# A change to a kernel

A Trainium2 kernel in raw Bass. Each change is traced through the code before it is run; then its result is given, and at the end why.

## The inputs

From the reference program:

~~~python
D_MODEL = 1024
BATCH = 1
SEQ = 512
DEPTH = 2
MIX_WIDTH = D_MODEL
MLA_WIDTH = D_MODEL // 2
SGU_WIDTH = D_MODEL // 4
POOL_WIDTH = D_MODEL // 4
MLA_HEADS = 4
V_HEAD = MLA_WIDTH // MLA_HEADS
QK_NOPE = 64
QK_ROPE = 32
QK_HEAD = QK_NOPE + QK_ROPE
Q_LORA = D_MODEL // 4
KV_LORA = D_MODEL // 8
ROPE_THETA = 10000.0
Q_BLOCK = 128
SGU_HEADS = 4
SGU_HEAD_DIM = SGU_WIDTH // SGU_HEADS
CHUNK = 128
POOL_WINDOWS = (2, 4, 8, 16)
POOL_GROUPS = len(POOL_WINDOWS)
POOL_GROUP_DIM = POOL_WIDTH // POOL_GROUPS
IN_WIDTH = Q_LORA + KV_LORA + QK_ROPE + 2 * SGU_WIDTH + POOL_WIDTH
FFN_HIDDEN = -(-8 * D_MODEL // (3 * 256)) * 256
EPS = 1e-6
N_MIXERS = 3
PLE_DIM = 256
D_FF = 4 * D_MODEL
RMS_EPS = 1e-6
SC_WIDTH = 3
ATTN_HEAD_DIM = 128
ATTN_HEADS_PER_GROUP = D_MODEL // ATTN_HEAD_DIM
DILATED_PATTERNS = ((128, 1), (512, 4), (2048, 16))
N_ATTN_GROUPS = len(DILATED_PATTERNS)
ROPE_THETA_2 = 500000.0
ROPE_DIM = ATTN_HEAD_DIM // 4
D_RNN = 1280
N_LRU_BLOCKS = 10
def setup_inputs(seed=0):
    out = dict(first_inputs(seed))
    for name, value in second_inputs(seed + 1).items():
        if name != "x":
            out[name + "_2"] = value
    return out
def setup_inputs(seed=0):
    import zlib
    import numpy as np
    out = dict(_drawn_inputs(seed))
    spreads = {}
    factors = {'g_mix_norm': 3.517,
     'g_q_lat': 8.0,
     'g_kv_lat': 4.245,
     'g_q_head': 7.304,
     'g_k_head': 7.752,
     'g_sgu_v': 46.781,
     'b_spatial': 34.461,
     'g_out_mla': 19.668,
     'g_out_sgu': 25.855,
     'g_out_pool': 30.512,
     'g_ffn_norm': 6.238,
     'norm_ple_2': 64.0,
     'norm_mix_2': 8.0,
     'norm_mlp_2': 8.0,
     'attn_w_qkv_2': 8.0,
     'attn_w_o_2': 8.0,
     'ple_w_gate_2': 3.58}
    for name, (base, spread) in spreads.items():
        noise = np.random.default_rng([zlib.crc32(name.encode()), seed]).standard_normal(out[name].shape)
        drawn = base * np.exp(spread * noise) if base else spread * noise
        out[name] = __import__('jax').numpy.asarray(drawn.astype(out[name].dtype))
    for name, factor in factors.items():
        out[name] = (out[name] * factor).astype(out[name].dtype)
    return out
~~~

## The kernel

This version passes the check below. Parts that the changes do not touch are left out, as marked.

~~~python
import math
from contextlib import ExitStack, contextmanager
import numpy as np
import concourse.bass as bass
from concourse import mybir
F32 = mybir.dt.float32
F32R = mybir.dt.float32r
BF16 = mybir.dt.bfloat16
I32 = mybir.dt.int32
ACT = mybir.ActivationFunctionType
ALU = mybir.AluOpType
P = 128
# ... lines 13 to 15 left out
Q_LORA, KV_LORA, ROPE = 256, 128, 32
NOPE, QK_HEAD, V_HEAD, HEADS = 64, 96, 128, 4
# ... lines 18 to 23 left out
BLOCKS = 16
SLAB = BLOCKS * P
EPS = 1e-6
MASKED = -1e30
TOK = T // P
LOW_PIECES = 4
HALF = T // 2
LAST_TILES = [(m, slice(0, T), m) for m in range(6)] + \
    [(m, slice(h * HALF, (h + 1) * HALF), (6 if h == 0 else 0) + m - 6) for h in range(2) for m in (6, 7)]
# ... lines 33 to 37 left out
COLUMN_AT = {name: sum(n for _, n in COLUMNS[:i]) for i, (name, _) in enumerate(COLUMNS)}
N_COLUMNS = sum(n for _, n in COLUMNS)
# ... lines 40 to 52 left out
class Phase:
    def __init__(self, kind, layer, gain, before):
        self.kind, self.layer = kind, layer
        self.gain = COLUMN_AT[gain] + layer * DT
        self.slab = before.slab + KINDS[before.kind]["slabs"] if before else 0
# ... lines 58 to 72 left out
PIECED = 3
# ... lines 74 to 76 left out
PAIR_AT = (0, 512, 1024, 1408, PROBS)
EXCHANGE = 384
CEILING = 80.0
def tile_columns(n):
    at = 256 * n if n <= 4 else 1152 + 256 * (n - 5)
    return at, P if n == 4 else 2 * P
def tile_slot(n):
    return n % 4, n // 4
def split_base_mix(p):
    return SPLITS_MIX * p.layer
def split_base_ple(p):
    return 2 * SPLITS_MIX + (2 + LATE_HEADS) * p.layer
def split_base_attn():
    return 2 * SPLITS_MIX + 2
def two_pi_parts():
    parts, rest = [], 2 * math.pi
    for _ in range(3):
# ... lines 94 to 102 left out
        self.eng, self.sem, self.count, self.extra = eng, sem, 0, 0
# ... lines 104 to 114 left out
def build(nc, a):
    ctx = ExitStack()
    with ctx:
        def sb(name, shape, dt=F32, stack=ctx):
            return stack.enter_context(nc.sbuf_tensor(name, shape, dt))
        def sem(name):
            return ctx.enter_context(nc.semaphore(name))
# ... lines 122 to 128 left out
        stage = sb("w_stage", [P, 2, SLAB])
        wh = sb("w_high", [P, 2, SLAB], F32R)
        wl = sb("w_low", [P, 2, SLAB], F32R)
# ... lines 132 to 134 left out
        ones = sb("ones", [P, P])
# ... lines 136 to 192 left out
        mix_high = [mha[:, k, :] for k in range(HEADS)] + [mhb[:, k, :] for k in range(4)]
        mix_low = [mla_[:, k, :] for k in range(HEADS)] + [mlb[:, k, :] for k in range(4)]
# ... lines 195 to 207 left out
        RSH = 7
        repeated = {2: W[:, RSH, :], 3: pa[:, 0:T], 4: W[:, RSH, :]}
        ps = ctx.enter_context(nc.psum_tensor("psum", [P, 8, T], F32))
        stage_landed = [sem("stage_landed0"), sem("stage_landed1")]
        high_written = sem("high_written")
        slab_split = sem("slab_split")
        slab_done = sem("slab_done")
        tile_done = sem("tile_done")
        drained = [sem(f"drained{b}") for b in range(8)]
        const_landed = sem("const_landed")
        ident_landed = sem("ident_landed")
        positions_landed = sem("positions_landed")
# ... lines 220 to 225 stand in the diff
        halves_set = sem("halves_set")
        x_scaled = sem("x_scaled")
        x_low = sem("x_low")
        x_updated = sem("x_updated")
        x_summed = sem("x_summed")
        gate_scaled = sem("gate_scaled")
        squares_ready = sem("squares_ready")
        squares_added = sem("squares_added")
        summed = sem("summed")
        rstd_ready = sem("rstd_ready")
        act_fn = sem("act_fn")
        product_ready = sem("product_ready")
# ... lines 238 to 299 left out
        def gcol(c, rows=P):
            return cols[0:rows, c:c + 1]
        def tile_end(ph, j):
            slab, tile = ph
            return (tile_done, tile + j // 2 + 1) if j % 2 == 0 else (slab_done, slab + j // 2 + 1)
        def out_run(p):
            return p.slab + KINDS[p.kind]["slabs"] - 4, p.tile + KINDS[p.kind]["tiles"] - 4
        def last_results(p):
# ... lines 308 to 310 left out
            return [(tile_done, t + m + 1) for m in range(DT - 1)] + [(slab_done, s)]
        def turned_count(p, r):
            return p.drain[6 + r % 2] + (5 if r % 2 == 0 else 3) + r // 2 + 1
        def x_ready(p, before, m):
            if before is None:
                return (x_landed[m], 16)
            if before.kind == "ple":
                return (x_updated, DT * before.layer + m + 1)
# ... lines 319 to 340 left out
        def _(sp):
            def piece(n, q):
                part = slice(q * SLAB // LOW_PIECES, (q + 1) * SLAB // LOW_PIECES)
                sp.dma_start(stage[:, n % 2, part], a["wstream"][n][:, part]).then_inc(piece_landed[n][q], 16)
            sp.dma_start(cols[:], a["cols"]).then_inc(const_landed, 16)
            for q in range(LOW_PIECES):
# ... lines 347 to 349 left out
            for q in range(LOW_PIECES):
                piece(1, q)
            sp.wait_ge(slab_split, 1)
            for q in range(LOW_PIECES):
# ... lines 354 to 358 left out
            sp.wait_ge(slab_split, 2)
            sp.dma_start(stage[:, 1, :], a["wstream"][3]).then_inc(stage_landed[1], 16)
# ... lines 361 to 363 left out
            with sp.Fori(2, N_SLABS // 2) as i:
                for s in range(2):
                    sp.wait_ge(slab_split, i * 2 + (s - 1))
                    sp.dma_start(stage[:, s, :], a["wstream"][bass.ds(i * 2 + s, 1)].rearrange("a p c -> (a p) c")) \
                        .then_inc(stage_landed[s], 16)
            for h in range(2):
                part = slice(h * HALF, (h + 1) * HALF)
# ... lines 371 to 375 left out
        def _(pool):
            pool.memset(ones[:], 1.0).then_inc(ones_set, 1)
# ... lines 378 to 385 left out
            def split_pieces(n):
                s = n % 2
                for q in range(LOW_PIECES):
                    part = slice(q * SLAB // LOW_PIECES, (q + 1) * SLAB // LOW_PIECES)
                    pool.wait_ge(piece_landed[n][q], 16)
                    pool.nop(nofuse=True)
                    pool.tensor_scalar(wh[:, s, part], stage[:, s, part], 1.0, 1.0, ALU.mult, ALU.mult).then_inc(piece_high, 1)
                    pool.wait_ge(piece_high, LOW_PIECES * n + q + 1)
                    pool.tensor_tensor(wl[:, s, part], stage[:, s, part], wh[:, s, part].bitcast(F32), ALU.subtract) \
                        .then_inc(piece_split, 1)
                pool.wait_ge(piece_split, LOW_PIECES * (n + 1))
                pool.sem_inc(slab_split, 1)
            def split(s, landed, n):
                pool.wait_ge(stage_landed[s], landed)
                pool.nop(nofuse=True)
                for q in range(LOW_PIECES):
                    part = slice(q * SLAB // LOW_PIECES, (q + 1) * SLAB // LOW_PIECES)
                    last = pool.tensor_scalar(wh[:, s, part], stage[:, s, part], 1.0, 1.0, ALU.mult, ALU.mult)
                last.then_inc(high_written, 1)
                pool.wait_ge(high_written, n)
                for q in range(LOW_PIECES):
                    part = slice(q * SLAB // LOW_PIECES, (q + 1) * SLAB // LOW_PIECES)
                    last = pool.tensor_tensor(wl[:, s, part], stage[:, s, part], wh[:, s, part].bitcast(F32), ALU.subtract)
                last.then_inc(slab_split, 1)
            def one(n):
                at_least(pool, slab_done, n - 1)
                if n < PIECED:
                    split_pieces(n)
                else:
                    split(n % 2, 16 * (n // 2 - 1 + n % 2), n + 1 - PIECED)
            def split_run(a, b):
# ... lines 417 to 428 stand in the diff
                for f in range(2):
                    chain(pool.memset(pin[:, f, 0:16], 0.0))
                    n = T + 16
                    pool.wait_ge(drained[2 + f], p.drain[2 + f] + 3)
                    chain(tt(pa[:, 1:n], pin[:, f, 1:n], pin[:, f, 0:n - 1], ALU.add))
                    if f == 0:
                        chain(tt(pb[64:P, 16:n], pa[64:P, 16:n], pa[64:P, 14:n - 2], ALU.add))
                    else:
                        chain(tt(pb[:, 3:n], pa[:, 3:n], pa[:, 1:n - 2], ALU.add))
                        chain(tt(pa[:, 7:n], pb[:, 7:n], pb[:, 3:n - 4], ALU.add))
                        chain(tt(pb[64:P, 16:n], pa[64:P, 16:n], pa[64:P, 8:n - 8], ALU.add))
                    chain(tt(pa[64:P, 16:n], pb[64:P, 16:n], inv[64:P, f, :], ALU.mult))
                    chain(tt(pa[0:64, 16:n], pa[0:64, 16:n], inv[0:64, f, :], ALU.mult))
                    tt(pin[:, f, 16:], pa[:, 16:n], pin[:, f, 16:], ALU.subtract).then_inc(pool_ready, 1)
                    pool.wait_ge(pool_ready, 2 * p.layer + f + 1)
            def pieces(n, highs, lows):
                s = n % 2
                for q in highs:
                    part = slice(q * SLAB // LOW_PIECES, (q + 1) * SLAB // LOW_PIECES)
                    if q == 0:
                        pool.wait_ge(slab_done, n - 1)
                        pool.wait_ge(stage_landed[s], 16 * (n // 2 - 1 + n % 2))
                        pool.nop(nofuse=True)
                    ins = pool.tensor_scalar(wh[:, s, part], stage[:, s, part], 1.0, 1.0, ALU.mult, ALU.mult)
                    if q == LOW_PIECES - 1:
                        ins.then_inc(high_written, 1)
                for q in lows:
                    part = slice(q * SLAB // LOW_PIECES, (q + 1) * SLAB // LOW_PIECES)
                    if q == 0:
                        pool.wait_ge(high_written, n + 1 - PIECED)
                    ins = pool.tensor_tensor(wl[:, s, part], stage[:, s, part], wh[:, s, part].bitcast(F32), ALU.subtract)
                    if q == LOW_PIECES - 1:
                        ins.then_inc(slab_split, 1)
            def scale_head(H):
                pool.wait_ge(factors_made, H + 1)
                for n in range(2, TILES):
                    at, w = tile_columns(n)
                    a, set_ = tile_slot(n)
                    tile = probs[:, H % 2, at:at + w]
                    pool.tensor_scalar(tile, tile, fac[:, H % 2, 3, a, set_:set_ + 1], None, ALU.mult).then_inc(tile_scaled, 1)
            def split_head(p, h):
                if h == 0:
                    pool.wait_ge(slab_done, p.slab + 36)
# ... lines 472 to 474 left out
                pool.tensor_tensor(o2l[:, h, :], o2[:, h, :], o2h[:, h, :].bitcast(F32), ALU.subtract).then_inc(early_split, 1)
# ... lines 476 to 479 left out
                    if batch == 0:
                        pieces(late, *((range(4), ()), ((), (0, 1)), ((), (2, 3)), ((), ()))[j])
                    else:
                        for h in ((0, 1), (2, 3), (4,), (5,))[j]:
                            split_head(p, h)
                if batch == 1:
                    pieces(late, range(4), range(4))
            at = 0
            for p in PHASES:
                if p.kind == "mix":
                    split_run(at, p.slab + 6)
# ... lines 491 to 496 stand in the diff
                        attention(p, batch)
                        at = p.slab + 18 * batch + 20
            split_run(at, N_SLABS)
        @block.tensor
        def _(pe):
            def triple(out, wa, wb, ra, rb, start, stop):
                pe.matmul(out, wa, ra, start=start, stop=False)
                pe.matmul(out, wa, rb, start=False, stop=False)
                return pe.matmul(out, wb, ra, start=False, stop=stop)
            def blk(s, b):
                return wh[:, s, b * P:(b + 1) * P], wl[:, s, b * P:(b + 1) * P]
# ... lines 508 to 512 left out
            def take(p, b):
                at_least(pe, drained[b], p.drain[b] + used[b])
                used[b] += 1
# ... lines 516 to 518 left out
            def rms_sum(p):
                take(p, 7)
# ... lines 521 to 523 left out
                pe.matmul(ps[:, 7, :], ones[:], W[:, ACC, :], start=True, stop=True).then_inc(summed, 1)
            def token_sum(p, b, tiles):
                take(p, b)
# ... lines 527 to 529 left out
                for c in range(TOK):
                    last = pe.matmul(ps[:, b, c:c + 1], W[:, ACC, c * P:(c + 1) * P], ones[:, 0:1], start=True, stop=True)
                last.then_inc(summed, 1)
            def busy_work(b, n):
                for _ in range(n):
                    pe.matmul(ps[:, b, :], xh[:, 0, 0:P], xh[:, 0, :], start=True, stop=True)
            def spread_norm(p, b, before=0):
                take(p, b)
# ... lines 538 to 543 left out
            def slab_two_tiles(s, banks, before, rh, rl):
                for m in range(2):
                    before(banks[m])
                    for k in range(8):
                        last = triple(ps[:, banks[m], :], *blk(s, 2 * k + m), rh[k], rl[k], k == 0, k == 7)
                    last.then_inc(tile_done if m == 0 else slab_done, 1)
            def first_slab(p, banks):
                s = p.slab
                if s:
                    pe.wait_ge(slab_split, s + 1)
                for m in range(2):
                    take(p, banks[m])
                for k in range(8):
# ... lines 557 to 559 left out
                    for m in range(2):
                        last = triple(ps[:, banks[m], :], *blk(s % 2, 2 * k + m), high_of(p, k), low_of(p, k), k == 0, k == 7)
                        if k == 7:
                            last.then_inc(tile_done if m == 0 else slab_done, 1)
                if s:
                    rms_sum(p)
            def second_slab(p, banks):
                for b in banks:
                    take(p, b)
                for k in range(8):
                    if k % 2 == 0:
                        pe.wait_ge(piece_split, LOW_PIECES + k // 2 + 1)
                    for m in range(2):
                        last = triple(ps[:, banks[m], :], *blk(1, 2 * k + m), xh[:, k, :], xl[:, k, :], k == 0, k == 7)
                        if k == 7:
                            last.then_inc(tile_done if m == 0 else slab_done, 1)
                    if k == 1:
                        rms_sum(PHASES[0])
            def plain_slab(p, j, banks, rh=x_high, rl=x_low_part):
                pe.wait_ge(slab_split, p.slab + j + 1)
                slab_two_tiles((p.slab + j) % 2, banks, lambda b: take(p, b), rh, rl)
            def down(p, j0, slabs, hh, hl, hid0):
                def body(slot, split_at, hid_at, at, first, last):
                    pe.wait_ge(slab_split, split_at)
                    pe.wait_ge(hidden_low, hid_at)
                    for m in range(8):
                        if first:
                            take(p, m)
                        for kk in range(2):
                            out = triple(ps[:, m, :], *blk(slot, 8 * kk + m), at(hh, kk), at(hl, kk),
                                         first and kk == 0, last and kk == 1)
                        if last and m < 7:
                            out.then_inc(tile_done, 1)
                    out.then_inc(slab_done, 1)
# ... lines 594 to 598 left out
                with pe.Fori(0, rounds) as i:
# ... lines 600 to 606 left out
            def up(p, j0, slabs, opening):
                done = 0
                if opening:
                    first_slab(p, (0, 1))
                    plain_slab(p, 1, (2, 3))
# ... lines 612 to 614 left out
                with pe.Fori(0, rounds) as i:
                    for r in range(2):
                        s = p.slab + j0 + done + r
                        pe.wait_ge(slab_split, i * 2 + (s + 1))
# ... lines 619 to 621 left out
            def out_projection(p, rh, rl, part_ready):
                j0 = KINDS[p.kind]["slabs"] - 4
                pe.wait_ge(slab_split, p.slab + j0 + 1)
                for ks in (range(0, 6), range(6, 8)):
                    for m in range(2):
                        if ks[0] == 0:
                            take(p, m)
                        for k in ks:
                            if m == 0:
                                part_ready(k)
                            last = triple(ps[:, m, :], *blk((p.slab + j0) % 2, 2 * k + m), rh[k], rl[k], k == 0, k == 7)
                        if ks[-1] == 7:
                            last.then_inc(tile_done if m == 0 else slab_done, 1)
                for j in range(1, 4):
                    plain_slab(p, j0 + j, (2 * j, 2 * j + 1), rh, rl)
# ... lines 637 to 643 left out
            def conv(p):
                first_slab(p, (0, 1))
                for j in range(1, 6):
                    plain_slab(p, j, (2 * (j % 3), 2 * (j % 3) + 1))
                base = [p.drain[b] + used[b] for b in range(6)]
                s0 = p.slab + 6
                for j in range(6):
                    s = s0 + j
                    pe.wait_ge(slab_split, s + 1)
                    slab_two_tiles(s % 2, (2 * (j % 3), 2 * (j % 3) + 1), lambda b: take(p, b), x_high, x_low_part)
                out_projection(p, tiles(hh2), tiles(hl2), lambda k: pe.wait_ge(hidden_low, p.hidden + k + 1))
            def half_sum(h, squares):
                pe.wait_ge(squares_added, sums[0] + squares)
                for c in range(2):
                    at = h * HALF + c * P
                    last = pe.matmul(ps[:, 2 + h, c:c + 1], W[:, ACC, at:at + P], ones[:, 0:1], start=True, stop=True)
# ... lines 660 to 665 left out
            def last_gates(p):
                s = (p.slab + 4) % 2
                for n, (m, part, b) in enumerate(LAST_TILES[6:]):
                    take(p, b)
                    for k in range(8):
                        if (n, k) == (3, 5):
                            take(p, 2)
                            half_sum(0, 8)
                        last = triple(ps[:, b, part], *blk(s, 2 * k + m - 6), xh[:, k, part], xl[:, k, part], k == 0, k == 7)
                    last.then_inc(last_tile_done, 1)
                half_turn(0)
            def ple(p):
                pe.wait_ge(slab_split, p.slab + 1)
                pe.wait_ge(split_low, split_base_ple(p) + 2)
                s = p.slab % 2
                for m in range(8):
                    take(p, m)
                    for kk in range(2):
                        last = triple(ps[:, m, :], *blk(s, 8 * kk + m), ph[:, kk, :], pl[:, kk, :], kk == 0, kk == 1)
                    last.then_inc(tile_done if m < 7 else slab_done, 1)
                for j in range(4):
                    pe.wait_ge(slab_split, p.slab + 2 + j)
                    if j == 0:
                        take(p, 0)
                        take(p, 1)
                        for k in range(8):
                            pe.wait_ge(x_low, 8 * p.norm + k + 1)
                            for m in range(2):
                                last = triple(ps[:, m, :], *blk((p.slab + 1) % 2, 2 * k + m), xh[:, k, :], xl[:, k, :],
                                              k == 0, k == 7)
                                if k == 7:
                                    last.then_inc(tile_done if m == 0 else slab_done, 1)
                        rms_sum(p)
                        continue
                    if j == 3 and p.layer == 1:
                        last_gates(p)
                        continue
                    for m in range(2):
                        take(p, 2 * j + m)
                        for k in range(8):
                            last = triple(ps[:, 2 * j + m, :], *blk((p.slab + 1 + j) % 2, 2 * k + m), xh[:, k, :], xl[:, k, :],
                                          k == 0, k == 7)
                        last.then_inc(tile_done if m == 0 else slab_done, 1)
            def turn_rstd(p, b):
                take(p, b)
# ... lines 711 to 715 left out
            def turn_rstd_twice(p, b):
                take(p, b)
# ... lines 718 to 722 left out
            def narrow_sum(rows, at):
                n = narrow[0]
                pe.wait_ge(narrow_squares, n + 1)
                for c in range(TOK):
                    last = pe.matmul(ps[:, 6, at + c:at + c + 1], W[rows, n % 2, c * P:(c + 1) * P], ones[rows, 0:1],
                                     start=True, stop=True)
                last.then_inc(narrow_summed, 1)
                narrow[0] += 1
# ... lines 731 to 738 left out
            def mix(p):
                L = p.layer
                s0 = p.slab
                first_slab(p, (0, 1))
                if L:
                    plain_slab(p, 1, (2, 3))
                else:
                    second_slab(p, (2, 3))
                    pe.wait_ge(ident_landed, 16)
                turn_rstd(p, 6)
                s = (s0 + 2) % 2
                pe.wait_ge(slab_split, s0 + 3)
                for c in range(TOK):
                    if c % 2 == 0:
# ... lines 753 to 766 stand in the diff
                for h in range(HEADS):
                    take(p, h % 2)
                    for kk in range(2):
                        last = triple(ps[:, h % 2, :], *blk(s, 2 * h + kk), lath[:, kk, :], latl[:, kk, :], kk == 0, kk == 1)
                    last.then_inc(tile_done, 1)
                    if h == 1:
                        take(p, 6)
                    if h >= 1:
                        narrow_sum(slice(0, QK_HEAD), TOK * (h - 1))
                for j in range(HEADS // 2):
                    take(p, 2 + j)
                    triple(ps[:, 2 + j, :], *blk(s, 8 + j), lath[:, 2, :], latl[:, 2, :], True, True).then_inc(tile_done, 1)
                    if j == 0:
                        narrow_sum(slice(0, QK_HEAD), TOK * 3)
                for c in range(TOK):
                    take(p, 4 + c % 2)
                    triple(ps[:, 4 + c % 2, :], lath[:, 2, c * P:(c + 1) * P], latl[:, 2, c * P:(c + 1) * P],
                           wh[:, s, 12 * P:16 * P], wl[:, s, 12 * P:16 * P], True, True) \
                        .then_inc(tile_done if c < 3 else slab_done, 1)
                    if c in (0, 2):
                        paired_sum(c // 2)
                def input_steps(j, steps):
                    slab = s0 + 4 if j >= 2 else s0 + 5
                    for k in steps:
                        if k == 0:
                            if j % 2 == 0:
                                pe.wait_ge(slab_split, slab + 1)
                            take(p, j)
                        last = triple(ps[:, j, :], *blk(slab % 2, 2 * k + j % 2), xh[:, k, :], xl[:, k, :], k == 0, k == 7)
                        if k == 7:
                            last.then_inc(tile_done if j % 2 == 0 else slab_done, 1)
                def spread(h):
                    b = 7 - h % 2
                    pe.wait_ge(factors_ready, L * HEADS + h + 1)
                    take(p, b)
# ... lines 802 to 809 left out
                def gate_products():
                    pe.wait_ge(sgu_norm, L + 1)
                    for f in range(2):
                        take(p, 2 + f)
# ... lines 814 to 819 left out
                def pool_products():
                    for f in range(2):
                        take(p, 2 + f)
# ... lines 823 to 830 left out
                def values(h):
                    r = TOK * h + TOK - 1
                    pe.wait_ge(drained[6 + r % 2], turned_count(p, r))
                    take(p, h % 2)
# ... lines 835 to 839 left out
                for t in range(steps + 2):
                    if t < steps:
# ... lines 842 to 847 left out
                        take(p, b)
# ... lines 849 to 857 left out
                    if t >= 2:
# ... lines 859 to 861 left out
                        take(p, b)
# ... lines 863 to 867 left out
                def out_part(m, parts):
                    if parts[0] == 6:
                        if m % 2 == 0:
                            pe.wait_ge(slab_split, s0 + 7 + m // 2)
                        take(p, m)
                    for k in parts:
                        last = triple(ps[:, m, :], *blk((s0 + 6 + m // 2) % 2, 2 * k + m % 2), mix_high[k], mix_low[k], k == 6, k == 3)
# ... lines 875 to 879 left out
                out_part(2, (6, 7))
                out_part(1, (6, 7))
                token_sum(p, 4, HEADS)
                out_part(3, (6, 7))
                pe.wait_ge(split_low, split_base_mix(p) + 7)
                out_part(0, (4, 5))
                spread_norm(p, 4)
                for m in range(1, 4):
                    out_part(m, (4, 5))
                for m in range(4):
                    for k in range(4):
                        if m == 0:
# ... lines 892 to 899 stand in the diff
                if k == 2:
                    at_least(pe, stats_used, H)
                for n in (2 * k, 2 * k + 1):
                    if n < 4:
                        for g in (1, 2):
                            at = (n % 2) * 256 + (g - 1) * P
                            last = pe.matmul(ps[:, k, at:at + P], qk2[:, 4 * g + h, n * P:(n + 1) * P],
                                             qk2[:, 12 + 4 * g + h, n * P:(n + 1) * P], start=True, stop=True)
                    else:
                        i = n - 4
                        at, w = tile_columns(n)
                        at -= PAIR_AT[k]
                        last = pe.matmul(ps[:, k, at:at + w], qk2[:, h, i * P:(i + 1) * P],
# ... lines 913 to 922 left out
            def turn_pair(H, k):
# ... lines 924 to 931 left out
                for n in range((PAIR_AT[k + 1] - PAIR_AT[k]) // P):
                    at = PAIR_AT[k] + n * P
                    last = pe.transpose(ps[:, 4 + k % 2, n * P:(n + 1) * P], probs[:, H % 2, at:at + P], ident[:])
# ... lines 935 to 953 left out
            def attn(p):
                s0 = p.slab
                def half_slab(slab, m, rh, rl, ks, ready=None):
                    for k in ks:
                        if ready is not None and m == 0:
                            ready(k)
                        last = triple(ps[:, m, :], *blk(slab % 2, 2 * k + m), rh[k], rl[k], k == 0, k == 7)
                        if k == 7:
                            last.then_inc(tile_done if m == 0 else slab_done, 1)
# ... lines 963 to 976 left out
                for batch in range(2):
                    j0 = 18 * batch
                    if batch == 0:
                        first_slab(p, (0, 1))
                        plain_slab(p, 1, (2, 3), attn_high, attn_low)
                        turn_rstd_twice(p, 6)
                    else:
                        plain_slab(p, j0 + 1, (2, 3), attn_high, attn_low)
                    base = [p.drain[b] + used[b] for b in range(4)]
                    with pe.Fori(0, 5) as i:
                        for r in range(2):
                            s = s0 + j0 + 2 + r
                            pe.wait_ge(slab_split, i * 2 + (s + 1))
# ... lines 990 to 993 left out
                    for g in range(GROUPS):
                        for half in range(2):
# ... lines 996 to 1001 left out
                            s = s0 + j0 + 12 + 2 * g + half
                            pe.wait_ge(slab_split, s + 1)
                            for c in range(TOK):
# ... lines 1005 to 1007 left out
                                if half == 0:
                                    take(p, 4 + c)
# ... lines 1010 to 1014 left out
                                for k in range(4):
# ... lines 1016 to 1020 left out
                                    last = triple(ps[:, 4 + c, :], la, lb, wh[:, s % 2, k * 512:(k + 1) * 512],
                                                  wl[:, s % 2, k * 512:(k + 1) * 512], kk == 0, kk == 7)
                                if half == 1 and c < 3:
                                    last.then_inc(tile_done, 1)
                            last.then_inc(slab_done, 1)
# ... lines 1026 to 1054 left out
                    slab = s0 + j0 + 18
                    pe.wait_ge(slab_split, slab + 1)
                    pe.wait_ge(tile_masked, TILES * (H + 1))
                    take(p, 0)
                    take(p, 1)
# ... lines 1060 to 1064 left out
                    else:
# ... lines 1066 to 1071 left out
                        half_slab(slab, 0, rh, rl, (7,), head_split)
                        half_slab(slab, 1, rh, rl, (7,))
                        pe.wait_ge(stats_used, H + 1)
                        plain_slab(p, j0 + 19, (2, 3), rh, rl)
                        for b in (0, 1):
                            pe.wait_ge(pair_copied[b + 2], H + 1)
                        plain_slab(p, j0 + 20, (4, 5), rh, rl)
                        pe.wait_ge(o_copied, H + 1)
                        plain_slab(p, j0 + 21, (6, 7), rh, rl)
            def final(p):
                take(p, 3)
                half_sum(1, 10)
# ... lines 1084 to 1089 stand in the diff
                programs[p.kind](p)
        @block.scalar
        def _(act):
            step = Chain(act, act_step)
            state = dict(sq=0, sums=0, landed=0)
            reader = [None, None]
            def load(dst, src):
                act.dma_start(dst, src).then_inc(phase_landed, 16)
                state["landed"] += 16
            def square(src, rows=P, p=None, m=None):
                n = state["sq"]
                if reader[n % 2]:
                    act.wait_ge(*reader[n % 2])
                dst = W[0:rows, SQ[n % 2], :]
# ... lines 1104 to 1114 left out
            def root(b, n, rows=P):
# ... lines 1116 to 1118 left out
                act.activation(W[0:rows, ROOT, :], ps[0:rows, b, :], ACT.Sqrt, scale=1.0 / n,
                               bias=gcol(COLUMN_AT["eps"], rows)).then_inc(drained[b], 1)
# ... lines 1121 to 1163 left out
            def ffn(p):
# ... lines 1165 to 1172 left out
                with act.Fori(0, FFN_TILES // 2) as i:
                    pair(i, lambda m: hh1[:, bass.ds(i * 2 + m, 1), :].rearrange("p a t -> p (a t)"))
            def mlp(p):
                if p.kind == "mlp":
                    load_p(p)
                for half in range(2):
                    h0 = p.hidden + 16 * half
                    with act.Fori(0, 8) as i:
# ... lines 1181 to 1184 left out
            def load_p(p):
                load(pj[:, 0:2, :], a["p"][p.layer].rearrange("(k p) t -> p k t", p=P))
# ... lines 1187 to 1193 left out
            def ple_projection(p):
                for m in range(DT):
                    act.wait_ge(*((tile_done, p.tile + m + 1) if m < 7 else (slab_done, p.slab + 1)))
# ... lines 1197 to 1200 left out
            def last_gates(p):
                for n, (m, part, b) in enumerate(LAST_TILES):
                    act.wait_ge(gate_scaled, DT * p.layer + n + 1)
# ... lines 1204 to 1206 left out
                    act.wait_ge(x_updated, DT * p.layer + n + 1)
# ... lines 1208 to 1215 left out
            def ple_gate(p):
                following = PHASES[PHASES.index(p) + 1]
                if p.layer == 0:
                    act.wait_ge(slab_done, p.slab)
# ... lines 1220 to 1223 left out
                for m in range(DT):
                    act.wait_ge(gate_scaled, DT * p.layer + m + 1)
# ... lines 1226 to 1230 left out
            def mix_loads(p):
                act.wait_ge(slab_done, p.slab)
                mix_constants(load, p.layer)
            nsq = [0]
            def narrow_square(src, rows):
                n = nsq[0]
                at_least(act, narrow_summed, n - 1)
                act.activation(W[rows, n % 2, :], src, ACT.Square).then_inc(narrow_squares, 1)
                nsq[0] += 1
            def narrow_root(p, k, dst, src, n):
                act.wait_ge(var_ready, 3 * p.layer + k)
                act.activation(dst, src, ACT.Sqrt, scale=1.0 / n, bias=col("eps")).then_inc(var_root, 1)
            def mix(p):
                L = p.layer
                if L:
                    mix_loads(p)
                every, rot = slice(0, P), slice(64, 96)
# ... lines 1248 to 1259 left out
                for c in range(TOK):
                    if c % 2 == 0:
                        act.wait_ge(*((tile_done, p.tile + 4) if c < 2 else (slab_done, p.slab + 3)))
# ... lines 1263 to 1271 left out
                rows = slice(0, QK_HEAD)
                for h in range(HEADS):
                    act.wait_ge(tile_done, t0 + h + 1)
                    narrow_square(ps[rows, h % 2, :], rows)
                    gain = COLUMN_AT["q_head"] + L
                    act.activation(qk1[rows, 2 * h, :], ps[rows, h % 2, :], ACT.Copy, scale=cols[rows, gain:gain + 1]) \
                        .then_inc(drained[h % 2], 1)
                for j in range(HEADS // 2):
                    act.wait_ge(tile_done, t0 + HEADS + j + 1)
                    narrow_square(ps[:, 2 + j, :], every)
                    gain = COLUMN_AT["k_nope"] + L
                    for e in range(2):
                        half = slice(NOPE * e, NOPE * (e + 1))
# ... lines 1285 to 1288 left out
                for c in range(TOK):
                    act.wait_ge(*((tile_done, t0 + 6 + c + 1) if c < 3 else (slab_done, p.slab + 4)))
# ... lines 1291 to 1303 left out
                def pool_split():
                    split_after(p, 3, mix_high[6:8], [po[:, 0, :], po[:, 1, :]])
# ... lines 1306 to 1334 left out
                split_after(p, 5, mix_high[4:6], [u[:, 0, :], u[:, 1, :]])
                state["sums"] += 3
                split_after(p, 7, mix_high[0:4], [o1[:, h, :] for h in range(HEADS)])
            def o_copy(p, h):
                act.wait_ge(values_done, p.layer * HEADS + h + 1)
                act.activation(o1[:, h, :], ps[:, h % 2, :], ACT.Copy).then_inc(drained[h % 2], 1)
            def split_after(p, n, dsts, srcs):
                for k, (dst, src) in enumerate(zip(dsts, srcs)):
                    act.wait_ge(scaled, DT * p.layer + n - 3 + k + 1)
                    split_tile(dst, src)
            def attn(p):
# ... lines 1346 to 1349 left out
                def exponential(H, n):
                    at, w = tile_columns(n)
                    a_, set_ = tile_slot(n)
                    stat_of = own[:, H % 2, a_, set_]
                    tile = probs[:, H % 2, at:at + w]
# ... lines 1355 to 1364 left out
                for batch in range(2):
                    t0 = p.tile + 21 * batch + 12
                    s0 = p.slab + 18 * batch + 12
                    H0 = BATCH_HEADS * batch
                    for g in range(GROUPS):
# ... lines 1370 to 1372 left out
                        for c in range(TOK):
                            if (g, c) == (2, 3):
                                stats_exponential(H0)
                            act.wait_ge(*((tile_done, t0 + 3 * g + c + 1) if c < 3 else (slab_done, s0 + 2 * g + 2)))
# ... lines 1377 to 1380 left out
                            at = 4 + c if g else 8 + c
                            act.activation(v2(g, c), ps[:, 4 + c, :], ACT.Copy, scale=stat[:, at:at + 1]).then_inc(drained[4 + c], 1)
# ... lines 1383 to 1400 left out
            act.activation(stat[:, 0:1], ones[:, 0:1], ACT.Square)
# ... lines 1402 to 1427 left out
        def _(dve):
# ... lines 1429 to 1447 left out
            def open_first(p):
                for m in range(DT):
                    dve.wait_ge(x_scaled, m + 1)
                    if m % 2:
                        dve.wait_ge(x_gained, m // 2 + 1)
                        tt(xl[:, m, :], ps[:, 6 + m // 2 % 2, :], xh[:, m, :].bitcast(F32), ALU.subtract).then_inc(x_low, 1)
                    else:
                        dve.scalar_tensor_tensor(out=xl[:, m, :], in0=x[:, m, :], scalar=gcol(p.gain + m),
                                                 in1=xh[:, m, :].bitcast(F32), op0=ALU.mult, op1=ALU.subtract).then_inc(x_low, 1)
# ... lines 1457 to 1466 left out
            def open_norm(p, first):
                for m in range(DT + 1):
                    if m >= 1:
                        dve.wait_ge(x_scaled, 8 * p.norm + m)
                        dve.scalar_tensor_tensor(out=xl[:, m - 1, :], in0=x[:, m - 1, :], scalar=gcol(p.gain + m - 1),
                                                 in1=xh[:, m - 1, :].bitcast(F32), op0=ALU.mult, op1=ALU.subtract) \
# ... lines 1473 to 1477 left out
            def low_of_sum(p, before, m):
                dve.wait_ge(x_scaled, 8 * p.norm + m + 1)
                src, order = summed_tile(p, before, m)
                dve.scalar_tensor_tensor(out=order(low_of(p, m)), in0=src, scalar=gcol(p.gain + m),
                                         in1=order(high_of(p, m).bitcast(F32)), op0=ALU.mult, op1=ALU.subtract).then_inc(x_low, 1)
            def accumulate_sum(p, before, m):
# ... lines 1484 to 1493 left out
                dve.sem_inc(drained[m], 1)
# ... lines 1495 to 1512 left out
            def ffn(p):
                with dve.Fori(0, FFN_TILES // 2) as i:
                    for m in range(2):
                        dve.wait_ge(*[(tile_done, i * 2 + (p.tile + 1)), (slab_done, i * 2 + (p.slab + 1))][m])
                        tt(W[:, m, :], ps[:, m, :], rstd[:], ALU.mult).then_inc(drained[m], 1)
                    for m in range(2):
                        dve.wait_ge(*[(tile_done, i * 2 + (p.tile + 2)), (slab_done, i * 2 + (p.slab + 2))][m])
                        tt(W[:, 2 + m, :], ps[:, 2 + m, :], rstd[:], ALU.mult).then_inc(drained[2 + m], 1)
                        dve.wait_ge(drained[2 + m], i + (p.drain[2 + m] + 1))
                        dve.wait_ge(act_fn, i * 2 + (p.layer * FFN_TILES + m + 1))
                        tt(W[:, 6 + m, :], W[:, 2 + m, :], W[:, 4 + m, :], ALU.mult).then_inc(product_ready, 1)
                    for m in range(2):
                        dve.wait_ge(hidden_high, i * 2 + (p.hidden + m + 1))
                        tt(hl1[:, bass.ds(i * 2 + m, 1), :].rearrange("p a t -> p (a t)"), W[:, 6 + m, :],
                           hh1[:, bass.ds(i * 2 + m, 1), :].rearrange("p a t -> p (a t)").bitcast(F32), ALU.subtract) \
                            .then_inc(hidden_low, 1)
            def mlp(p):
                for kk in range(2):
                    dve.wait_ge(split_high, split_base_ple(p) + kk + 1)
                    tt(pl[:, kk, :], pj[:, kk, :], ph[:, kk, :].bitcast(F32), ALU.subtract).then_inc(split_low, 1)
                for half in range(2):
                    h0, t0, s0 = p.hidden + 16 * half, p.tile + 15 * half, p.slab + 16 * half
                    d0 = [p.drain[b] + 5 * half for b in range(4)]
                    with dve.Fori(0, 4) as i:
                        for b in range(4):
                            m, j = b % 2, b // 2
                            dve.wait_ge(*[(tile_done, i * 2 + (t0 + j + 1)), (slab_done, i * 2 + (s0 + j + 1))][m])
# ... lines 1540 to 1544 left out
                            tt(hl2[:, bass.ds(i * 4 + b, 1), :].rearrange("p a t -> p (a t)"), W[:, 6 + m, :],
                               hh2[:, bass.ds(i * 4 + b, 1), :].rearrange("p a t -> p (a t)").bitcast(F32), ALU.subtract) \
                                .then_inc(hidden_low, 1)
                    if half == 0:
                        s, t = p.slab + 16, p.tile + 8
                        for m in range(DT):
                            dve.wait_ge(*((tile_done, t + m + 1) if m < 7 else (slab_done, s)))
                            tt(x[:, m, :], ps[:, m, :], x[:, m, :], ALU.add).then_inc(drained[m], 1)
            def conv(p):
# ... lines 1554 to 1559 left out
                for j in range(DT // 2):
# ... lines 1561 to 1574 left out
                    for m in range(2):
# ... lines 1576 to 1579 left out
                        dve.sem_inc(product_ready, 1)
                        dve.wait_ge(hidden_high, p.hidden + f + 1)
                        tt(hl2[:, f, :], W[:, 6 + m, :], hh2[:, f, :].bitcast(F32), ALU.subtract).then_inc(hidden_low, 1)
            def last_gates(p, following, run, fn0):
# ... lines 1584 to 1589 left out
                def results(h, tiles):
                    part = slice(h * HALF, (h + 1) * HALF)
# ... lines 1592 to 1607 left out
                for n, (m, part, b) in enumerate(LAST_TILES):
# ... lines 1609 to 1622 left out
                    if n < 9:
                        dve.wait_ge(x_updated, DT * p.layer + n + 1)
                        dve.sem_inc(drained[b], 1)
# ... lines 1626 to 1653 left out
            def rotate(tile, r0, signal):
                rows = slice(r0, r0 + ROPE)
# ... lines 1656 to 1658 left out
                tt(tile[rows, :], W[rows, RSH, :], tile[rows, :], ALU.add).then_inc(signal, 1)
            def columns_of_rstd(p, b, dst):
                dve.wait_ge(rstd_turned, (2 if p.kind == "attn" else p.layer) + 1)
# ... lines 1662 to 1664 left out
            def apply(tile, gain, rs, n_signal=scaled):
                rows = tile.shape[0]
                return dve.scalar_tensor_tensor(out=tile, in0=tile, scalar=cols[0:rows, gain:gain + 1], in1=rs,
                                                op0=ALU.mult, op1=ALU.mult)
            def mix(p):
# ... lines 1670 to 1677 left out
                def low_of_latent(j):
                    gain = COLUMN_AT["q_lat"] + 2 * L + j if j < 2 else COLUMN_AT["kv_lat"] + L
                    dve.wait_ge(split_high, sb0 + j + 1)
                    dve.scalar_tensor_tensor(out=latl[:, j, :], in0=ps[:, j, :], scalar=gcol(gain), in1=lath[:, j, :].bitcast(F32),
                                             op0=ALU.mult, op1=ALU.subtract).then_inc(drained[j], 1)
# ... lines 1683 to 1691 left out
                dve.sem_inc(split_low, 3)
# ... lines 1693 to 1697 left out
                dve.sem_inc(drained[3], 1)
# ... lines 1699 to 1762 left out
                def gate(f):
# ... lines 1764 to 1769 left out
                    dve.sem_inc(drained[2 + f], 1)
# ... lines 1771 to 1778 left out
                def repeat_norm(b, n):
                    state["sums"] += 1
                    dve.wait_ge(summed, state["sums"])
                    at = 4 * b + 16
# ... lines 1783 to 1799 left out
                def free_bank(b):
                    dve.wait_ge(scaled, state["scaled"])
                    dve.sem_inc(drained[b], 1)
                def low_out(first, k0, tiles):
                    for n, tile in enumerate(tiles):
                        k = k0 + n
                        dve.wait_ge(split_high, sb0 + first + n + 1)
                        tt(mix_low[k], tile, mix_high[k].bitcast(F32), ALU.subtract).then_inc(split_low, 1)
# ... lines 1808 to 1850 left out
            def attn(p):
                d = p.drain
                rows = slice(0, ROPE)
# ... lines 1854 to 1879 left out
                def mask_tile(H, n):
                    at, w = tile_columns(n)
# ... lines 1882 to 1922 left out
                for batch in range(2):
                    t0, s0 = p.tile + 21 * batch, p.slab + 18 * batch
                    for part in range(2):
                        for n in range(12):
                            at = 12 * part + n
                            dve.wait_ge(*tile_end((s0, t0), at))
# ... lines 1929 to 1961 left out
                for n in range(LATE_HEADS):
                    h = GHEADS - LATE_HEADS + n
                    dve.wait_ge(split_high, split_base_attn() + n + 1)
                    tt(o2l[:, h, :], o2[:, h, :], o2h[:, h, :].bitcast(F32), ALU.subtract).then_inc(split_low, 1)
# ... lines 1966 to 2040 left out
        for part in range(2):
# ... lines 2042 to 2079 left out
    eye, nothing = np.eye(32, dtype=np.float32), np.zeros((P, 32), np.float32)
# ... lines 2081 to 2108 left out
~~~

## The check

Each version is built for the chip and then run in the instruction-level simulator with its race detector on. The run must end, and the outputs must be finite and agree with the reference within bounds. A version can fail by a data race, a semaphore race, a deadlock, NaN or inf, wrong values, a read of memory that it has not written, or a refusal by the build. The simulator fills memory that was never written with NaN and refuses most reads of bytes that still belong to an earlier tile.

## Change 1, to the kernel above

~~~diff
--- before.py
+++ after.py
@@ -220,6 +220,8 @@
         piece_landed = [[sem(f"piece_landed{n}_{q}") for q in range(LOW_PIECES)] for n in range(PIECED)]
         piece_high = sem("piece_high")
         piece_split = sem("piece_split")
+        third_high = sem("third_high")
+        third_split = sem("third_split")
         x_landed = [sem(f"x_landed{m}") for m in range(DT)]
         x_gained = sem("x_gained")
         ones_set = sem("ones_set")
@@ -417,12 +419,27 @@
                 while a < PIECED or a % 2:
                     one(a)
                     a += 1
-                with pool.Fori(a // 2, b // 2) as i:
-                    for s in range(2):
-                        pool.wait_ge(slab_done, i * 2 + (s - 1))
-                        split(s, i * 16 + 16 * (s - 1), i * 2 + (s + 1 - PIECED))
+                if a // 2 < b // 2:
+                    with pool.Fori(a // 2, b // 2) as i:
+                        for s in range(2):
+                            pool.wait_ge(slab_done, i * 2 + (s - 1))
+                            split(s, i * 16 + 16 * (s - 1), i * 2 + (s + 1 - PIECED))
                 if b % 2:
                     one(b - 1)
+            def split_third(p):
+                n = p.slab + 8
+                pool.wait_ge(slab_done, n - 1)
+                pool.wait_ge(stage_landed[n % 2], 16 * (n // 2 - 1 + n % 2))
+                pool.nop(nofuse=True)
+                for q in range(LOW_PIECES):
+                    part = slice(q * SLAB // LOW_PIECES, (q + 1) * SLAB // LOW_PIECES)
+                    pool.tensor_scalar(wh[:, n % 2, part], stage[:, n % 2, part], 1.0, 1.0, ALU.mult, ALU.mult).then_inc(third_high, 1)
+                    pool.wait_ge(third_high, LOW_PIECES * p.layer + q + 1)
+                    pool.tensor_tensor(wl[:, n % 2, part], stage[:, n % 2, part], wh[:, n % 2, part].bitcast(F32), ALU.subtract) \
+                        .then_inc(third_split, 1)
+                pool.wait_ge(third_split, LOW_PIECES * (p.layer + 1))
+                pool.sem_inc(high_written, 1)
+                pool.sem_inc(slab_split, 1)
             chain = Chain(pool, pool_step)
             def windows(p):
                 tt = pool.tensor_tensor
@@ -491,6 +508,9 @@
                     at = p.slab + 6
                     pool.wait_ge(phase_landed, 16 * MIX_LOADS * (p.layer + 1))
                     windows(p)
+                    split_run(at, p.slab + 8)
+                    split_third(p)
+                    at = p.slab + 9
                 if p.kind == "attn":
                     for batch in range(2):
                         split_run(at, p.slab + 18 * batch + 19)
@@ -753,14 +773,16 @@
                         take(p, 4 + c // 2)
                     out = ps[:, 4 + c // 2, (c % 2) * 256:(c % 2) * 256 + 256]
                     for k in range(8):
+                        if c == 1 and k % 3 == 0:
+                            if k == 0:
+                                take(p, 6)
+                            narrow_sum(slice(0, P), TOK * (k // 3))
                         ha, la = xh[:, k, c * P:(c + 1) * P], xl[:, k, c * P:(c + 1) * P]
                         hb, lb = wh[:, s, k * 256:(k + 1) * 256], wl[:, s, k * 256:(k + 1) * 256]
                         last = triple(out, ha, la, hb, lb, k == 0, k == 7)
                     last.then_inc(tile_done if c < 3 else slab_done, 1)
-                    if c == 0:
-                        take(p, 6)
-                        for n, rows in enumerate([slice(0, P), slice(0, P), slice(0, P), slice(64, 96)]):
-                            narrow_sum(rows, TOK * n)
+                    if c == 1:
+                        narrow_sum(slice(64, 96), TOK * 3)
                 s = (s0 + 3) % 2
                 pe.wait_ge(slab_split, s0 + 4)
                 pe.wait_ge(split_low, split_base_mix(p) + 3)
@@ -892,8 +914,16 @@
                             pe.wait_ge(split_low, split_base_mix(p) + 7 + k + 1)
                         last = out_part(m, (k,))
                     last.then_inc(tile_done if m % 2 == 0 else slab_done, 1)
-                for j in (2, 3):
-                    plain_slab(p, 6 + j, (2 * j, 2 * j + 1), mix_high, mix_low)
+                for m in (4, 5):
+                    take(p, m)
+                for k in range(8):
+                    if k % 2 == 0:
+                        pe.wait_ge(third_split, LOW_PIECES * L + k // 2 + 1)
+                    for m in (4, 5):
+                        last = triple(ps[:, m, :], *blk((s0 + 8) % 2, 2 * k + m - 4), mix_high[k], mix_low[k], k == 0, k == 7)
+                        if k == 7:
+                            last.then_inc(tile_done if m == 4 else slab_done, 1)
+                plain_slab(p, 9, (6, 7), mix_high, mix_low)
             def scores(H, k):
                 h = H % BATCH_HEADS
                 at_least(pe, tile_masked, TILES * (H - 1) + 2 * k + 2)
@@ -1084,6 +1114,8 @@
                 half_turn(1)
             pe.wait_ge(ones_set, 1)
             pe.wait_ge(halves_set, 4)
+            for _ in range(18):
+                pe.matmul(ps[:, 6, 0:P], ones[:], ones[:], start=True, stop=True)
             programs = dict(mix=mix, ffn=ffn, conv=conv, mlp=mlp, ple=ple, attn=attn, final=final)
             for p in PHASES:
                 start_phase(p)
~~~

### Trace

1. The hunks in diff order.
 - Semaphores `third_high` and `third_split` are added.
 - `split_run` guards its `Fori`. `split_third(p)` splits slab `p.slab + 8` in four pieces, touching `stage`, `wh`, `wl`, `high_written` and `slab_split`.
 - The Pool mix driver now calls `split_run(at, p.slab + 8)`, then `split_third(p)`, then sets `at = p.slab + 9`.
 - PE `mix`: the four `narrow_sum` calls on bank 6 move from after c = 0 into c = 1, at k = 0, 3, 6, and after its increment.
 - PE `mix`: slab 8 runs k-outer on banks 4 and 5 behind `third_split`; slab 9 stays plain.
 - PE start: 18 matmuls `ones` by `ones` go into `ps[:, 6, 0:P]`.

2. Guarded `split_run`. For layer 0, `p.slab` is 0: `split_run(6, 8)` gives `Fori(3, 4)`, one trip, slabs 6 and 7. At i = 3, s = 0 it waits `slab_done` 5 and `stage_landed[0]` 32; `one(6)` would wait 5 and 16*(3-1+0) = 32, so they agree. If a phase base were odd, `one(a)` takes slab+6, the loop is empty and skipped, and `one(b - 1)` takes slab+7. Each slab is split once for either parity.

3. `split_third`, layer 0, n = 8. It waits `slab_done` 7, meaning slab 6, the previous user of slot 0, is finished. The landing wait is 16*(4-1) = 48, the same formula as `one`. Piece q writes columns 512q to 512q+511 of `wh`, and `third_high` reaches q+1 before the subtract reads them. The last piece awaits 4. For layer 1 the waits run 5 to 8. Only Pool increments these two semaphores, and the operands are the same SBUF forms that `split_pieces` uses.

4. Do `high_written` and `slab_split` keep their counts? `split(…, n + 1 - PIECED)` for slab 9 expects 7. Slabs 3 to 7 give 5, the `sem_inc` gives 6, slab 9 gives 7. `slab_split` becomes 9 only after `third_split >= 4`, so SP may refill the stage safely. Both counts hold.

5. PE reads of slab 8. Block 2k + m - 4 occupies piece (2k + m - 4)//4 = k//2. At k = 0 the wait is 1, at k = 2 it is 2, at k = 6 it is 4, and only pieces 0 to 3 respectively are touched. `mix_high`/`mix_low` 0 to 7 were already all used by the preceding `out_part` calls on the same queue, with their `split_low` waits. Banks 4 and 5 are separate banks, so the two open groups with `start` at k = 0 do not clear each other's bits. The increments remain one `tile_done` then one `slab_done`. Both takes are before the loop, each still waiting the bank's drain; the producers of those drains consume work issued earlier, so no circular wait is visible.

6. Could the moved narrow sums deadlock? Counts of `tile_done` after `p.tile`: 1 and 2 from the first two slabs, 3 from c = 0, 4 from c = 1. ACT's `narrow_square` n waits `narrow_summed` n-1. Sum 0 to 2 run inside c = 1 and sum 3 after its increment. ACT's loop over c first waits `tile_done` p.tile+4, which occurs before sum 3 and needs sums 0 to 2 only. Previously all four squares were available without that increment, so they do not depend on it. Bank 6 sums write columns 0 to 3, 4 to 7, 8 to 11 and 12 to 15. Their `start=True` clears bits of bank 6 only, per the PSUM page of the Trainium skill, so the open group in bank 4 is unaffected. This closes.

7. The startup matmuls. The printed lines are
 `pe.wait_ge(ones_set, 1)`, `pe.wait_ge(halves_set, 4)`, then `for _ in range(18): pe.matmul(ps[:, 6, 0:P], ones[:], ones[:], …)`.
 `ones` is written by Pool before `ones_set`, so the operands are initialised, and 128 fp32 columns fit the bank. There is no `take`, no wait tied to bank 6 and no increment.

8. Who else holds bank 6 at that moment? `open_first` on DVE: for odd m it waits `x_gained, m // 2 + 1` and reads `ps[:, 6 + m // 2 % 2, :]`. By hand: m = 1 reads bank 6, m = 3 bank 7, m = 5 bank 6, m = 7 bank 7. The read at m = 1 covers columns 0 to 511, which include the 128 columns that PE now writes. The result must be x times gain, so another engine puts that product there before `x_gained`. Pool cannot reach PSUM, and DVE itself waits for the signal, which points to ACT; its exact lines are left out.

9. Does any edge order the matmuls before that write or after that read? To be ordered before, the writer or DVE would have to wait on something PE signals after the 18 matmuls. The matmuls carry no increment. The first PE completion signal printed in phase 0 is `tile_done` at k == 7 of `first_slab`, whose operands `xl[:, 1, :]` and `xl[:, 5, :]` come from the very reads in question. A wait on it by those readers would be circular, so there is none. To be ordered after, PE would need, before the loop, a wait on a signal that follows the read, such as `x_low`; it waits only `ones_set` and `halves_set`, neither of which is signalled by `open_first`.

10. Might timing separate them? `ones_set` comes from Pool's first memset, while x arrives by DMA, and the 18 fp32 matmuls take time. Even where they finish first, no semaphore establishes it. If they overlap, the PSUM page of the Trainium skill states that two engines on one bank and quadrant at once is a collision, reads or writes, and a matmul value of 128 could replace x times gain. The earlier version reached bank 6 from PE first in `turn_rstd`, after every k step of the first slab had consumed `xl`, so it was ordered.

11. The piecewise split, the k-outer slab and the moved sums close on counts. The startup loop leaves PE writes of bank 6 unordered with the gained-x write and with DVE's read at m = 1. That is present on every schedule as a missing edge and lies at the very start, ahead of any numeric effect. The forecast is a data race on PSUM bank 6; the residual doubt is the left-out writer of `x_gained`.

Verdict before the run: it fails with a data race (chance of passing: 9 in 100).

### Result

The version failed with a data race.

~~~text
PsumBankConflict: PSUM bank conflict (core 0): Activation WRITE(psum) and the earlier PE WRITE(psum) both use PSUM bank 6, partitions 0-31, and nothing orders them: the earlier instruction is PE instruction #17 and engine Activation is only synchronized with PE instructions through #0.
Prior Instruction I-759 :  PE Matmult out=[dt.float32@psum_set+3072:[[4096, 128], [1, 128]]] in=[dt.float32@ones_set:[[128, 128], [1, 128]], dt.float32@ones_set:[[128, 128], [1, 128]]] start_tensor_calc=True stop_tensor_calc=True tile_size=(128, 128) tile_position=(0, 0) 
Current Instruction I-8664 : ACT Activation wait:S[x_landed1]>=16 out=[dt.float32@psum_set+3072:[[4096, 128], [1, 512]]] in=[dt.float32@x_res_set+512:[[4096, 128], [1, 512]], 0, dt.float32@cols_sb_set+1:[[148, 128], [1, 1]], 0] func=ActivationFunctionType.Copy  update:S[x_gained]++1
~~~

## Trying a fix

Steps 8 and 9 found it: ACT's Copy of x tile 1 into psum+3072 (bank 6), gated by x_landed1 and raising x_gained, is unordered against the startup matmuls through PE #17. The loop needs a bank whose next user is PE itself: first_slab's bank 0.

~~~diff
--- before.py
+++ after.py
@@ -1116,5 +1116,5 @@
             pe.wait_ge(halves_set, 4)
             for _ in range(18):
-                pe.matmul(ps[:, 6, 0:P], ones[:], ones[:], start=True, stop=True)
+                pe.matmul(ps[:, 0, 0:P], ones[:], ones[:], start=True, stop=True)
             programs = dict(mix=mix, ffn=ffn, conv=conv, mlp=mlp, ple=ple, attn=attn, final=final)
             for p in PHASES:
~~~

All 18 matmuls stay, now in bank 0. The PE queue then reaches first_slab, whose k = 0 matmul overwrites bank 0 with start=True, and readers wait for the later tile_done. No count or space changes. The risk is a left-out early user of bank 0, or a fault in the third-slab split or the moved sums that this race hid; their counts closed in steps 2 to 6. Chance of passing: 88 in 100.

The patched version passed the check.

The run confirms that bank 0 is free for the 18 matmuls in the simulator, and the check found no second fault; the patched version was not run on a chip. The patch cures the fault: the filler keeps its count and operands, adds no wait, and gives up no part of the change. No other printed place needs mending. The split of slab 8 and the moved sums passed with it, but no run tested either alone.

## Why change 1 failed

The rule comes from the message and from the Trainium skill's PSUM page: two engines on one bank and quadrant need an ordering, whichever addresses they use. Before the change, PE had no printed use of that bank until the first slab had consumed the low parts made from it.

A chip would be at risk too. An overlap is a bank collision, on which a ScalarE write is mostly dropped, and a matmul landing after the Copy leaves 128 in the first 128 columns. Whether the two overlap in time on a chip was not tested.

The trace in hindsight. The cause reached is the real one. Steps 7 to 9 decided it, and they hold. The matmul value of 128, the landing waits 32 and 48, and the `high_written` count of 7 all recount correctly.

Step 8 inferred from left-out lines that ACT writes the gained tile; the message confirms it. Step 9 inferred that no wait exists; the message confirms this for the ACT write. The DVE read was not reported separately. The closures of steps 2 to 6 are supported by the pass of the patched version, which keeps all those hunks.

To carry over. When filler matmuls are added at the start of a kernel, list every engine that writes or reads the chosen PSUM bank before PE's first real use of it, and look for a wait that orders them against the filler. The absence of a reader for the filler's result does not make its bank free.
